# A change to a kernel

A Trainium2 kernel in Tile for eight cores. Each change is traced through the code before it is run; then its result is given, and at the end why.

## The inputs

From the reference program:

~~~python
D_MODEL = 1024
BATCH = 1
SEQ = 256
DEPTH = 1
RWKV_HEAD_DIM = 64
RWKV_DIM = D_MODEL // 2
RWKV_HEADS = RWKV_DIM // RWKV_HEAD_DIM
DECAY_RANK = 64
ICLR_RANK = 64
GATE_RANK = 128
GN_EPS = 64e-5
ATTN_HEAD_DIM = 64
ATTN_DIM = D_MODEL // 2
ATTN_HEADS = ATTN_DIM // ATTN_HEAD_DIM
MOBA_BLOCK = 256
MOBA_TOPK = 3
Q_BLOCK = 128
ROPE_THETA = 500000.0
ROPE_DIM = ATTN_HEAD_DIM // 4
NEG_INF = -1e30
N_BRANCHES = 2
N_EXPERTS = 32
TOP_K = 4
D_EXPERT = D_MODEL
SWIGLU_LIMIT = 7.0
SWIGLU_ALPHA = 1.702
EXPERT_ROW_BLOCK = 128
DEEPNORM_ALPHA = (2.0 * DEPTH) ** 0.25
DEEPNORM_BETA = (8.0 * DEPTH) ** -0.25
LN_EPS = 1e-5
RWKV_COLS = 3 * RWKV_DIM + DECAY_RANK + ICLR_RANK + GATE_RANK
ATTN_COLS = 3 * ATTN_DIM
GATE_COLS = N_BRANCHES * D_MODEL
IN_COLS = RWKV_COLS + ATTN_COLS + GATE_COLS
RWKV_SPLITS = (RWKV_DIM, 2 * RWKV_DIM, 3 * RWKV_DIM, 3 * RWKV_DIM + DECAY_RANK, 3 * RWKV_DIM + DECAY_RANK + ICLR_RANK)
kernel_name = 'rwkv7_moba_gated_hybrid_moe_block'
~~~

The reference program's inputs, by name, type and shape, before any split over the cores:

~~~text
x: bfloat16 [1, 256, 1024]
ln1_g: bfloat16 [1, 1024]
ln1_b: bfloat16 [1, 1024]
ln2_g: bfloat16 [1, 1024]
ln2_b: bfloat16 [1, 1024]
w_in: bfloat16 [1, 1024, 5376]
shift_mix: bfloat16 [1, 1792]
decay_w0: bfloat16 [1, 512]
decay_up: bfloat16 [1, 64, 512]
iclr_a0: bfloat16 [1, 512]
iclr_up: bfloat16 [1, 64, 512]
gate_up: bfloat16 [1, 128, 512]
k_k: bfloat16 [1, 512]
k_a: bfloat16 [1, 512]
r_k: bfloat16 [1, 8, 64]
gn_g: bfloat16 [1, 512]
gn_b: bfloat16 [1, 512]
w_branch_rwkv: bfloat16 [1, 512, 1024]
w_branch_attn: bfloat16 [1, 512, 1024]
w_out: bfloat16 [1, 1024, 1024]
router_w: bfloat16 [1, 1024, 32]
router_b: bfloat16 [1, 32]
expert_w_in: bfloat16 [1, 32, 1024, 2048]
expert_b_in: bfloat16 [1, 32, 2048]
expert_w_out: bfloat16 [1, 32, 1024, 1024]
expert_b_out: bfloat16 [1, 32, 1024]
~~~

## The kernel

This version passes the check below. Parts that the changes do not touch are left out, as marked.

~~~python
import contextlib
import math
import numpy as np
import ml_dtypes
import concourse.bass as bass
import concourse.tile as tile
from concourse import mybir
BF = mybir.dt.bfloat16
F32 = mybir.dt.float32
ACT = mybir.ActivationFunctionType
OP = mybir.AluOpType
AX = mybir.AxisListType
GROUPS = [list(range(8))]
SHARD = ("core_a", "core_b", "hbm")
ALPHA = 2.0 ** 0.25
LN_EPS = 1e-5
GN_EPS = 64e-5
EXPM05 = math.exp(-0.5)
CAP = 56
NA = 54
NB = 10
WINDOW = 4
def input_shard_spec():
# ... lines 24 to 41 left out
    }
def _bf(a):
    return np.ascontiguousarray(np.asarray(a, np.float32)).astype(ml_dtypes.bfloat16)
def _constants():
    i = np.arange(128)
    eye = np.eye(128)
    strict = (i[:, None] < i[None, :]).astype(np.float32)
    incl = (i[:, None] <= i[None, :]).astype(np.float32)
    def merge(h):
        t, s = i[:, None], i[None, :]
        return ((t // (2 * h) == s // (2 * h)) & (t % (2 * h) >= h) & (s % (2 * h) < h)).astype(np.float32)
    nm = [-merge(h) for h in (1, 2, 4, 8, 16, 32, 64)]
    inv = np.power(500000.0, -np.arange(0, 16, 2, dtype=np.float64) / 16)
    ang = np.arange(256)[None, :] * inv[:, None]
    cos = np.concatenate([np.cos(ang), np.cos(ang)], 0)
    sin = np.concatenate([-np.sin(ang), np.sin(ang)], 0)
    rope = np.concatenate([np.concatenate([0.125 * cos, 0.125 * sin], 1), np.concatenate([cos, sin], 1)], 0)
    perm = np.zeros((64, 64))
    for j in range(8):
        perm[j, j + 8] = 1
        perm[j + 8, j] = 1
    perm2 = np.zeros((128, 128))
    perm2[:64, :64] = perm
    perm2[64:, 64:] = perm
    iota = np.tile(np.where(np.arange(64) < CAP, np.arange(64) - 256, -1024)[None, :], (128, 1))
    tok = i[:, None] % 32 == i[None, :] % 32
    neg = np.where(i[None, :] <= i[:, None], 0.0, -1e30)
    def pack(items):
        cols, parts, off = {}, [], 0
        for name, a in items:
            cols[name] = (off, off + a.shape[1])
            off += a.shape[1]
            parts.append(np.asarray(a, np.float32))
        return np.concatenate(parts, 1), cols
    sel = np.zeros((128, 64))
    for r in range(8):
        for p in range(16):
            for h in range(2):
                sel[16 * r + p, 32 * h + 2 * p + h] = 1
    tb, cb = pack([("eye", eye), ("perm", perm2), ("neg", neg), ("iota", iota), ("sI", strict - 256 * eye), ("sel", sel)])
    t8, c8 = pack([("nm", np.concatenate(nm, 1)), ("strict", strict), ("incl", incl), ("tok", tok)])
    return _bf(tb), cb, np.ascontiguousarray(t8.astype(np.int8)), c8, _bf(rope)
def kernel(tc, ins, outs):
    nc = tc.nc
    out = outs[0]
    table, cols, table8, cols8, rope = _constants()
    const_d = nc.inline_tensor(table, name="ktable")
    const8_d = nc.inline_tensor(table8, name="ktable8")
    rope_d = nc.inline_tensor(rope, name="krope")
    ncols = table.shape[1]
    V, S, P, T = nc.vector, nc.scalar, nc.gpsimd, nc.tensor
    nosync = mybir.DependencyInfo(mybir.DependencyClass.NoSync, mybir.DependencyReason.DATA)
    sync_dep = mybir.DependencyInfo(mybir.DependencyClass.Sync, mybir.DependencyReason.DATA)
    p2 = None
    lo64, hi64, full = slice(0, 64), slice(64, 128), slice(0, 128)
    with contextlib.ExitStack() as top:
        cst = top.enter_context(tc.sbuf_pool(name="cst", bufs=1))
        wa = top.enter_context(tc.sbuf_pool(name="wa", bufs=NA))
        pay = cst.tile([128, 2, 102], F32, name="pay")
        pays = cst.tile([128, 8, 2, 102], F32, name="pays")
        ct = cst.tile([128, ncols], BF, name="ct")
        def C(name, rows=slice(0, 128)):
            a, b = cols[name]
            return ct[rows, a:b]
        ct8 = cst.tile([128, table8.shape[1]], mybir.dt.int8, name="ct8")
        def C8(name):
            a, b = cols8[name]
            return ct8[:, a:b]
        ident = C("eye")
        selh = C("sel").rearrange("p (h j) -> p h j", h=2)
        ones = cst.tile([128, 128], BF, name="ones")
        colsF = cst.tile([128, 96], F32, name="colsF")
        rw = cst.tile([128, 8, 32], BF, name="rw")
        rwo = cst.tile([128, 32], BF, name="rwo")
        lnq = cst.tile([4, 4, 256], BF, name="lnq")
        qsel = cst.tile([4, 128], BF, name="qsel")
        rbt = cst.tile([1, 32], BF, name="rbt")
        bout = cst.tile([4, 1024], BF, name="bout")
        l2 = cst.tile([128, 2, 256], BF, name="l2")
        l1r = cst.tile([128, 2, 256], BF, name="l1r")
        swc = cst.tile([128, 64], F32, name="swc")
        rwog = cst.tile([128, 32], BF, name="rwog")
        tokf = cst.tile([128, 128], F32, name="tokf")
        epsr = cst.tile([128, 2], F32, name="epsr")
        mhalf = cst.tile([128, 2], F32, name="mhalf")
# ... lines 127 to 131 left out
        for j in range(2):
# ... lines 133 to 140 left out
            else:
                for a in range(8):
                    for e in (2, 3):
                        order.append((1, e, a, 0))
        chain = []
        def stream(pool, tag, item):
            kind, e, a, b = item
            t = pool.tile([128, 1024], BF, name=tag, tag=tag)
            if kind == 0:
                w1[e][a][b] = t
                src = wi[e][128 * a:128 * a + 128, 1024 * b:1024 * b + 1024]
            elif e < 2:
                w2[e][a] = t
                src = wo[e][128 * a:128 * a + 128, :]
            else:
                q, fh = a // 2, a % 2
                w2[e][a] = t
                src = wo[e].rearrange("(k p) n -> p k n", p=128)[:, 4 * fh:4 * fh + 4, 256 * q:256 * q + 256]
            dst = t[:] if not (kind == 1 and e >= 2) else t[:].rearrange("p (k n) -> p k n", k=4)
            d = nc.sync.dma_start(out=dst, in_=src)
            if len(chain) >= WINDOW:
                tc.add_manual_dep(d.ins, chain[-WINDOW].ins.name, sync_dep, reason="window")
            chain.append(d)
        with contextlib.ExitStack() as ph1:
# ... lines 165 to 167 left out
            def ps(shape, dt=F32):
                return qa.tile(shape, dt, name="psa", tag="psa")
            def pt(shape, dt=F32):
                return qb.tile(shape, dt, name="psb", tag="psb")
            ya = p1.tile([128, 8, 256], BF, name="ya")
            ma = p1.tile([128, 8, 256], BF, name="ma")
            cc = ph1.enter_context(tc.collective(replica_groups=GROUPS, shared_outs=[ya[:], ma[:], pays[:]], sems=4))
            def allgather(i, dst, src, pat, sizes=None):
                cc.remote_dma_broadcast_einops(dst, src, remote_sem=cc.sems[i], repeat=pat, sizes=sizes)
                cc.wait_inc(cc.sems[i], 16, acquire=[dst])
            sm = ins["shift_mix"]
            R = p1.tile([16, 128], BF, name="R")
            xs = p1.tile([128, 2, 1024], BF, name="xs", tag="xs")
            win = p1.tile([128, 8, 896], BF, name="win")
            wv = ins["w_in"][0].rearrange("(k p) n -> p k n", p=128)
            dup = p1.tile([64, 64], BF, name="dup")
            iup = p1.tile([128, 64], BF, name="iup")
            gup = p1.tile([128, 64], BF, name="gup")
            cosb = p1.tile([128, 2, 256], BF, name="cosb")
            S.dma_start(out=ct[:, 0:128], in_=const_d[:, 0:128])
            V.memset(R[:], 0.0)
            for h in range(2):
                nc.sync.dma_start(out=xs[:, h, :], in_=ins["x"][0][128 * h:128 * h + 128, :])
            S.dma_start(out=R[0:2, :], in_=sm[0, 1536:1792].rearrange("(a b) -> a b", a=2))
            S.dma_start(out=R[5:6, 0:64], in_=ins["decay_w0"][0:1, :])
            S.dma_start(out=R[6:7, 0:64], in_=ins["iclr_a0"][0:1, :])
            S.dma_start(out=dup[:], in_=ins["decay_up"][0])
            S.dma_start(out=iup[64:128, :], in_=ins["iclr_up"][0])
            nc.sync.dma_start(out=win[:, :, 0:256], in_=wv[:, :, 1536:1792])
            pool_pid = nc.gpsimd.partition_id()
            smh = sm[0, 0:1536].rearrange("(a b) -> a b", a=3)
            P.dma_start(out=R[2:5, 0:64], in_=smh[:, bass.ds(pool_pid * 64, 64)])
            P.dma_start(out=R[2:5, 64:128], in_=smh[:, bass.ds(pool_pid * 64, 64)])
            P.dma_start(out=R[7:8, 0:64], in_=ins["k_k"][0:1, :])
            P.dma_start(out=R[8:9, 0:64], in_=ins["k_a"][0:1, :])
            P.dma_start(out=R[9:10, 0:64], in_=ins["r_k"][0])
            sp_pid = nc.sync.partition_id()
            def head_load(dst, base):
                nc.sync.dma_start(out=win[:, :, dst:dst + 64], in_=wv[:, :, bass.ds(sp_pid * 64 + base, 64)])
            head_load(256, 512)
            head_load(320, 0)
            nc.sync.dma_start(out=ct8[:], in_=const8_d[:, :])
            head_load(384, 1024)
            nc.sync.dma_start(out=ct[:, 128:], in_=const_d[:, 128:])
# ... lines 212 to 214 left out
            P.memset(ones[:], 1.0)
            P.memset(cosb[lo64, 0, :], 0.125)
            P.memset(cosb[hi64, 0, :], 1.0)
            P.memset(cosb[:, 1, :], 0.0)
            for j in range(2):
                P.dma_start(out=cosb[64 * j:64 * j + 16, :, :], in_=rope_d[16 * j:16 * j + 16, :].rearrange("p (a t) -> p a t", a=2))
            for j in range(2):
                nc.sync.dma_start(out=win[:, :, 640 + 128 * j:768 + 128 * j],
                                  in_=wv[:, :, bass.ds(sp_pid * 128 + (3328 + 1024 * j), 128)])
            P.dma_start(out=gup[:], in_=ins["gate_up"][0])
            gnr = p1.tile([128, 2, 64], BF, name="gnr")
            P.dma_start(out=gnr[:, 0, :], in_=ins["gn_g"][0].partition_broadcast(128))
            P.dma_start(out=gnr[:, 1, :], in_=ins["gn_b"][0].partition_broadcast(128))
            for i in range(NA):
                stream(wa, "w", order[i])
            dve_pid = nc.vector.partition_id()
            junk = p1.tile([128, 4], F32, name="junk")
            onesf = p1.tile([64, 128], F32, name="onesf")
            V.memset(onesf[:], 1.0)
            V.tensor_copy(junk[lo64, :], onesf[:, bass.ds(dve_pid * 4, 4)])
            sh = []
            for j in range(4):
                t = p1.tile([128, 256], F32, name=f"sh{j}")
                sh.append(t)
                P.memset(t[:, 0:1], 0.0)
            cs = p1.tile([64, 2, 129], F32, name="cs")
            P.memset(cs[:, :, 0:1], 0.0)
            P.memset(mhalf[:], -0.5)
            identF = p1.tile([128, 128], F32, name="identF")
            P.tensor_copy(identF[:], ident)
            xT = p1.tile([128, 8, 256], BF, name="xT", tag="xT")
# ... lines 246 to 252 left out
            cA = p1.tile([128, 16], F32, name="cA")
            V.tensor_copy(cA[:], rp1[:])
            dv = p1.tile([128, 10], F32, name="dv")
            V.tensor_scalar(dv[:, 0:5], cA[:, 0:5], -1.0, 1.0, OP.mult, OP.add)
            V.tensor_scalar(dv[:, 5:7], cA[:, 5:7], 0.5, None, OP.mult)
            V.tensor_scalar(dv[:, 7:8], cA[:, 8:9], 0.5, None, OP.mult)
            V.tensor_scalar(dv[:, 8:9], cA[:, 8:9], -0.5, 1.0, OP.mult, OP.add)
            rkcol = p1.tile([64, 1], BF, name="rkcol")
            V.tensor_copy(rkcol[:], cA[0:64, 9:10])
            def proj(alloc, lo, m):
                p = alloc([m, 256])
                for kk in range(8):
                    T.matmul(p[:], lhsT=win[:, kk, lo:lo + m], rhs=xT[:, kk, :], start=(kk == 0), stop=(kk == 7))
                return p
            def shift_a(p, rows, ci, t):
                S.activation(t[rows, 1:256], p[rows, 0:255], ACT.Copy, scale=cA[rows, ci:ci + 1])
            def shift_b(dst, p, rows, ci, t):
                return V.scalar_tensor_tensor(dst, p[rows, :], dv[rows, ci:ci + 1], t[rows, :], OP.mult, OP.add)
            ch = lambda a: a.rearrange("p (c t) -> p c t", c=2)
            pA = proj(ps, 0, 128)
            xwa = p1.tile([128, 256], F32, name="xwa")
            shift_a(pA, full, 0, sh[0])
            shift_b(xwa[:], pA, full, 0, sh[0])
            txw = p1.tile([64, 256], BF, name="txw")
            S.activation(txw[:], xwa[lo64, :], ACT.Tanh)
            pC = proj(ps, 256, 128)
            kf = p1.tile([64, 256], F32, name="kf")
            rf = p1.tile([64, 256], F32, name="rf")
            shift_a(pC, lo64, 3, sh[1])
            xa = p1.tile([128, 256], BF, name="xa")
            V.tensor_copy(xa[hi64, :], xwa[hi64, :])
            shift_b(kf[:], pC, lo64, 3, sh[1])
            sq = p1.tile([64, 256], BF, name="sq")
            S.activation(sq[:], kf[:], ACT.Square, scale=cA[lo64, 7:8])
# ... lines 287 to 290 left out
            thw = p1.tile([64, 256], F32, name="thw")
            S.activation(thw[:], pw[:], ACT.Tanh, bias=dv[lo64, 5:6], scale=0.5)
            tha = p1.tile([64, 256], F32, name="tha")
# ... lines 294 to 297 left out
            rn = p1.tile([128, 2], F32, name="rn")
# ... lines 299 to 302 left out
            Pd = p1.tile([64, 2, 129], F32, name="Pd")
            iP = p1.tile([64, 2, 129], F32, name="iP")
# ... lines 305 to 307 left out
            for c in range(2):
                T.matmul(rnp[:, c * 128:c * 128 + 128], lhsT=rn[:, c:c + 1].to_broadcast([128, 64]), rhs=identF[:], start=True, stop=True)
            kr = p1.tile([64, 256], F32, name="kr")
            V.scalar_tensor_tensor(kr[:], kf[:], cA[lo64, 7:8], rnp[:], OP.mult, OP.mult)
            t1 = p1.tile([64, 256], F32, name="t1")
            V.scalar_tensor_tensor(ch(t1[:]), ch(tha[:]), 1.0, iP[:, :, 1:129], OP.add, OP.mult)
            AR = p1.tile([64, 2, 2, 128], BF, name="AR")
            BK = p1.tile([64, 2, 256], BF, name="BK")
            V.scalar_tensor_tensor(BK[:, 0, :], kr[:], 0.5, t1[:], OP.mult, OP.mult)
            ar0 = V.tensor_tensor(AR[:, :, 0, :], ch(kr[:]), Pd[:, :, 0:128], OP.mult)
            fac = p1.tile([64, 256], F32, name="fac")
            P.tensor_scalar(fac[:], tha[:], dv[lo64, 7:8], dv[lo64, 8:9], OP.mult, OP.add)
            k2 = p1.tile([64, 256], F32, name="k2")
            P.tensor_tensor(k2[:], kf[:], fac[:], OP.mult)
            P.tensor_tensor(ch(BK[:, 1, :]), ch(k2[:]), iP[:, :, 1:129], OP.mult)
            shift_a(pC, hi64, 2, sh[1])
            shift_b(rf[:], pC, hi64, 2, sh[1])
            P.tensor_tensor(AR[:, :, 1, :], ch(rf[:]), Pd[:, :, 1:129], OP.mult)
            vf = p1.tile([64, 256], BF, name="vf")
            Vt = p1.tile([128, 2, 64], BF, name="Vt")
            NR = p1.tile([128, 2, 256], BF, name="NR")
            MRr = p1.tile([128, 2, 128], BF, name="MRr")
            tk = p1.tile([128, 3, 64], BF, name="tk")
            qk = p1.tile([128, 256], BF, name="qk")
            r1 = p1.tile([128, 256], F32, name="r1")
            r2 = p1.tile([128, 256], F32, name="r2")
            qT = p1.tile([64, 256], BF, name="qT")
            kT = p1.tile([64, 256], BF, name="kT")
            va = p1.tile([128, 2, 64], BF, name="va")
            xgs = p1.tile([128, 256], F32, name="xgs")
            sxg = p1.tile([128, 256], BF, name="sxg")
            Gg = p1.tile([128, 2, 64], F32, name="Gg")
            Hh = p1.tile([128, 2, 64], F32, name="Hh")
            rkp = p1.tile([64, 256], BF, name="rkp")
            rh = p1.tile([128, 2, 64], BF, name="rh")
            XAT = p1.tile([64, 128], BF, name="XAT")
            yta = p1.tile([128, 2, 64], BF, name="yta")
            yt = p1.tile([128, 2, 64], BF, name="yt")
            yS = p1.tile([128, 256], BF, name="yS")
            pD = proj(pt, 384, 64)
            shift_a(pD, lo64, 4, sh[2])
            def after(x, y):
                tc.add_manual_dep(x.ins, y.ins.name, nosync, reason="order")
            after(shift_b(vf[:], pD, lo64, 4, sh[2]), ar0)
            pE = proj(pt, 448, 128)
            S.copy(qk[:], pE[:])
            rot = pt([128, 256])
            T.matmul(rot[:], lhsT=C("perm"), rhs=qk[:], start=True, stop=True)
            P.tensor_tensor(r2[:], qk[:], cosb[:, 0, :], OP.mult)
            after(V.tensor_tensor(r1[:], rot[:], cosb[:, 1, :], OP.mult), ar0)
            P.tensor_tensor(qT[:], r1[lo64, :], r2[lo64, :], OP.add)
            after(V.tensor_tensor(kT[:], r1[hi64, :], r2[hi64, :], OP.add), ar0)
            vp = pt([128, 2, 64])
            for c in range(2):
                for kk in range(8):
                    T.matmul(vp[:, c, :], lhsT=xT[:, kk, c * 128:c * 128 + 128], rhs=win[:, kk, 576:640], start=(kk == 0), stop=(kk == 7))
            after(V.tensor_copy(va[:], vp[:]), ar0)
            def nmask(j):
                a = cols8["nm"][0] + 128 * j
                return ct8[:, a:a + 128]
            MT, XX = [None, None], [None, None]
            for c in range(2):
# ... lines 370 to 373 left out
                Wn = p1.tile([128, 128], BF, name="Wn", tag=f"Wn{c}", bufs=2)
                V.tensor_tensor(Wn[:], smp[:, 0:128], nmask(0), OP.mult)
                MT[c] = p1.tile([128, 128], BF, name="MT", tag=f"MT{c}")
# ... lines 377 to 382 left out
                XX[c] = p1.tile([128, 256], BF, name="XX", tag=f"XX{c}", bufs=2)
                S.copy(XX[c][:], xp[:])
            def level(lev):
                for c in range(2):
                    wp = ps([128, 128])
                    T.matmul(wp[:], lhsT=MT[c][:], rhs=XX[c][:, 0:128], start=True, stop=True)
                    Wn = p1.tile([128, 128], BF, name="Wn", tag=f"Wn{c}", bufs=2)
                    V.tensor_tensor(Wn[:], wp[:], nmask(lev), OP.mult)
                    nX = p1.tile([128, 256], BF, name="XX", tag=f"XX{c}", bufs=2)
                    xp = ps([128, 256])
                    if lev < 6:
                        T.matmul(xp[:], lhsT=ident, rhs=XX[c][:], start=True, stop=False)
                        T.matmul(xp[:, 0:128], lhsT=XX[c][:, 128:256], rhs=Wn[:], start=False, stop=False)
                        T.matmul(xp[:, 128:256], lhsT=Wn[:], rhs=XX[c][:, 128:256], start=False, stop=True)
                        S.copy(nX[:], xp[:])
                    else:
                        T.matmul(xp[:, 128:256], lhsT=ident, rhs=XX[c][:, 128:256], start=True, stop=False)
                        T.matmul(xp[:, 128:256], lhsT=Wn[:], rhs=XX[c][:, 128:256], start=False, stop=True)
                        S.copy(nX[:, 128:256], xp[:, 128:256])
                    XX[c] = nX
            for lev in range(1, 7):
                level(lev)
            a8, b8 = cols8["strict"][0], cols8["incl"][1]
            maskSI = ct8[:, a8:b8]
            for c in range(2):
                s1 = pt([128, 256])
                T.matmul(s1[:], lhsT=BK[:, 1, c * 128:c * 128 + 128], rhs=AR[:, c, :, :].rearrange("p a t -> p (a t)"), start=True, stop=True)
                V.tensor_tensor(NR[:, c, :], s1[:], maskSI, OP.mult)
            tp = pt([128, 5, 64], BF)
            for c in range(2):
                T.transpose(tp[:, c, :], vf[:, c * 128:c * 128 + 128], C("eye", lo64)[:, 0:64])
            for j in range(2):
                T.transpose(tp[:, 2 + j, :], BK[:, j, 0:128], C("eye", lo64)[:, 0:64])
# ... lines 416 to 418 left out
            for c in range(2):
                s2 = pt([128, 128])
                T.matmul(s2[:], lhsT=BK[:, 0, c * 128:c * 128 + 128], rhs=AR[:, c, 1, :], start=True, stop=True)
                V.tensor_tensor(MRr[:, c, :], s2[:], C8("incl"), OP.mult)
            rp = pt([128, 2, 64])
            for c in range(2):
                T.matmul(rp[:, c, :], lhsT=NR[:, c, 0:128], rhs=Vt[:, c, :], start=True, stop=True)
            V.tensor_copy(rh[:], rp[:])
            pB = proj(pt, 128, 128)
            shift_a(pB, full, 1, sh[3])
            shift_b(xgs[:], pB, full, 1, sh[3])
            S.activation(xgs[:], xgs[:], ACT.Tanh, scale=0.5)
            P.tensor_scalar(sxg[:], xgs[:], 0.5, 0.5, OP.mult, OP.add)
            P.tensor_tensor(rkp[:], rf[:], k2[:], OP.mult)
            gp = pt([128, 2, 65])
            for c in range(2):
                T.matmul(gp[:, c, 0:64], lhsT=sxg[:, c * 128:c * 128 + 128], rhs=gup[:], start=True, stop=True)
                T.matmul(gp[:, c, 64:65], lhsT=rkp[:, c * 128:c * 128 + 128], rhs=rkcol[:], start=True, stop=True)
            bs = p1.tile([128, 2], F32, name="bs")
# ... lines 438 to 443 left out
            for c in range(2):
# ... lines 445 to 448 left out
                mx = p1.tile([128, 1], F32, name="mx", tag=f"mx{c}")
                V.tensor_reduce(mx[:], sp_[:], AX.X, OP.max, negate=True)
                pr = p1.tile([128, 256], BF, name="pr", tag=f"pr{c}")
                sm2 = p1.tile([128, 1], F32, name="sm2", tag=f"sm2{c}")
# ... lines 453 to 455 left out
            for c in range(2):
# ... lines 457 to 461 left out
                pT = p1.tile([128, 256], BF, name="pT", tag=f"pT{c}")
# ... lines 463 to 474 left out
            U = p1.tile([128, 2, 64], BF, name="U")
            ST = p1.tile([64, 64], BF, name="ST")
            ve = p1.tile([128, 2], F32, name="ve")
            for c in range(2):
# ... lines 479 to 497 left out
                st6 = p1.tile([128, 6], F32, name="st6", tag=f"st6{c}")
                mv = p1.tile([128, 2], F32, name="mv", tag=f"mv{c}")
# ... lines 500 to 503 left out
                yn = p1.tile([128, 64], F32, name="yn", tag=f"yn{c}")
# ... lines 505 to 512 left out
            wbr = p1.tile([128, 8, 128], BF, name="wbr")
            wout = p1.tile([128, 8, 128], BF, name="wout")
            R2 = p1.tile([96, 128], BF, name="R2")
            xo1 = p1.tile([128, 2, 128], BF, name="xo1")
# ... lines 517 to 525 left out
            gb8 = p1.tile([128, 2, 8], BF, name="gb8")
# ... lines 527 to 534 left out
            u0 = p1.tile([128, 256], F32, name="u0")
            u1 = p1.tile([128, 256], F32, name="u1")
            sg = p1.tile([128, 2, 256], F32, name="sg")
# ... lines 538 to 545 left out
            mg = p1.tile([128, 256], BF, name="mg")
# ... lines 547 to 555 left out
            rwb = p1.tile([128, 8, 64], BF, name="rwb")
# ... lines 557 to 560 left out
            for kk in range(8):
                T.matmul(swp[:], lhsT=ones[:], rhs=rwb[:, kk, :], start=(kk == 0), stop=False)
            T.matmul(swp[:, 32:64], lhsT=ones[0:1, :], rhs=rbt[:], start=False, stop=True)
            V.tensor_copy(swc[:], swp[:])
            V.tensor_copy(qsel[:].rearrange("k (q i) -> k q i", q=4), ident[0:4, 0:4].unsqueeze(2).to_broadcast([4, 4, 32]))
            for a, t in enumerate((l1r, l2)):
                lp_ = pt([128, 512])
                T.matmul(lp_[:], lhsT=qsel[:], rhs=lnq[:, 2 * a:2 * a + 2, :].rearrange("q a f -> q (a f)"), start=True, stop=True)
                S.copy(t[:].rearrange("p a f -> p (a f)"), lp_[:])
            zown = pay[:, :, 0:64].bitcast(BF)
            zT = p1.tile([128, 256], BF, name="zT")
# ... lines 572 to 596 left out
        def ps(shape, dt=F32):
            return psum.tile(shape, dt, name="ps", tag="ps")
        def pb(shape, dt=F32):
            return psb.tile(shape, dt, name="pb", tag="pb")
        def py(shape, dt=F32):
            return psy.tile(shape, dt, name="py", tag="py")
# ... lines 603 to 606 left out
        mv = p2.tile([128, 2, 2], F32, name="mv2")
        rstd = p2.tile([128, 2], F32, name="rstd")
        nmr = p2.tile([128, 2], F32, name="nmr")
        nmu = p2.tile([128, 2], F32, name="nmu")
        lg = p2.tile([128, 2, 32], F32, name="lg")
        top8 = p2.tile([128, 2, 8], F32, name="top8")
        e4 = p2.tile([128, 2, 4], F32, name="e4")
        esum = p2.tile([128, 2], F32, name="esum")
        mo = p2.tile([128, 2, 4], BF, name="mo")
        eo = p2.tile([128, 2, 4], F32, name="eo")
        wo_ = p2.tile([128, 2, 4], F32, name="wo_")
        lgo = p2.tile([128, 2, 4], F32, name="lgo")
        lsum = p2.tile([128, 2, 32], F32, name="lsum")
# ... lines 620 to 640 left out
        ppS = p2.tile([128, 2, 4], F32, name="ppS")
        cmx = p2.tile([128, 1], F32, name="cmx")
        cmi = p2.tile([128, 1], mybir.dt.int32, name="cmi")
# ... lines 644 to 646 left out
        zn = p2.tile([128, 2, 8, 128], BF, name="zn")
# ... lines 648 to 651 left out
        G = p2.tile([128, 2, 4, 64], BF, name="G")
        Gw = p2.tile([128, 2, 4, 64], BF, name="Gw")
        for h in range(2):
            V.tensor_tensor(G[:, h, :, :], C("iota").unsqueeze(1).to_broadcast([128, 4, 64]), pp[:, h, :].unsqueeze(2).to_broadcast([128, 4, 64]), OP.is_equal)
        xgT = p2.tile([128, 8, 4 * CAP], BF, name="xgT")
# ... lines 657 to 666 left out
        def seq(m):
            if pe:
                tc.add_manual_dep(m.ins, pe[-1].ins.name, nosync, reason="pe order")
            pe.append(m)
        def w_in(e, b):
            sl = slice(CAP * e, CAP * e + CAP)
            hp = ps([128, 2, 4, CAP])
            for kk in range(8):
                for half in range(2):
                    for j in range(4):
                        f = 4 * b + j
                        T.matmul(hp[:, half, j, :], lhsT=w1[e][kk][half][:, f * 128:f * 128 + 128], rhs=xgT[:, kk, sl], start=(kk == 0 and half == 0 and j == 0), stop=(kk == 7 and half == 1 and j == 3))
            hps.append(hp)
            swiglu(e, b)
# ... lines 681 to 693 left out
        acts = [p2.tile([128, 8, CAP], BF, name="act", tag="act", bufs=2) for _ in range(4)]
        def swiglu(e, b):
# ... lines 696 to 700 left out
            gh = p2.tile([128, 4, CAP], F32, name="gh", tag="gh", bufs=2)
            lh = p2.tile([128, 4, CAP], F32, name="lh", tag="lh", bufs=2)
            th = p2.tile([128, 4, CAP], F32, name="th", tag="th", bufs=2)
# ... lines 704 to 723 left out
        GwT = p2.tile([128, 2, 256], BF, name="GwT")
        tp = py([128, 2, 256], BF)
        for j in range(2):
            for h in range(2):
                T.transpose(tp[:, j, h * 128:h * 128 + 128], Gw[:, h, 2 * j:2 * j + 2, :].rearrange("p e s -> p (e s)"), ident)
        S.copy(GwT[:], tp[:])
        P.tensor_scalar(tokf[:], C8("tok"), 1.0 / 1024.0, None, OP.mult)
        P.memset(epsr[:, 0:1], 0.0)
        P.memset(epsr[:, 1:2], LN_EPS)
        bsel = p2.tile([4, 256], BF, name="bsel")
        V.tensor_scalar(bsel[:].rearrange("k (e s) -> k e s", e=4), ident[0:4, 0:4].unsqueeze(2).to_broadcast([4, 4, 64]), 2.0, None, OP.mult)
        def bias(dst, j, lo, n):
            return T.matmul(dst, lhsT=bsel[:, 128 * j:128 * j + 128], rhs=bout[:, lo:lo + n], start=True, stop=False)
        rc = [p2.tile([128, 2, 256], BF, name=f"rc{q}") for q in range(4)]
        fall = p2.tile([128, 8, 256], BF, name="fall")
# ... lines 739 to 741 left out
        selz = p2.tile([128, 2, 32], BF, name="selz")
# ... lines 743 to 749 left out
        x1r = p2.tile([128, 256], F32, name="x1r")
        x1b = p2.tile([128, 256], BF, name="x1b")
        V.scalar_tensor_tensor(x1r[:], xr[:], ALPHA, l1r[:, 0, :], OP.mult, OP.mult)
        V.scalar_tensor_tensor(x1b[:], l1r[:, 1, :], ALPHA, x1r[:], OP.mult, OP.add)
        Y01 = p2.tile([128, 1024], BF, name="Y01")
# ... lines 755 to 765 left out
        O01 = p2.tile([128, 4, 2, 256], BF, name="O01")
# ... lines 767 to 771 left out
        E = mybir.EngineType
        w_in_stream(3)
        REST = 256 - CAP
        NC = -(-REST // CAP)
        raw = [wa.tile([128, 1024], BF, name="w", tag="w") for _ in range(4)]
        Gr = p2.tile([128, 2, REST], BF, name="Gr")
        Gwr = p2.tile([128, 2, REST], BF, name="Gwr")
        ppc = p2.tile([128, NC, 2], F32, name="ppc")
        xgr = p2.tile([128, 8, REST], BF, name="xgr")
        actr = p2.tile([128, 8, REST], BF, name="actr")
        ghr = p2.tile([128, REST], F32, name="ghr")
        lhr = p2.tile([128, REST], F32, name="lhr")
        thr = p2.tile([128, REST], F32, name="thr")
        bs2 = p2.tile([4, 128], BF, name="bs2")
        GwTr = p2.tile([128, 2, 256], BF, name="GwTr")
        Yr = p2.tile([128, 2, 256], BF, name="Yr")
        n0, n1 = min(128, REST), max(REST - 128, 0)
        Y3 = p2.tile([128, 1024], BF, name="Y3")
        def warm(n):
            wt = pb([128, 8 * CAP])
            for _ in range(n):
                seq(T.matmul(wt[:], lhsT=ident, rhs=xgT[:, 0:2, :].rearrange("p a b -> p (a b)"), start=True, stop=True))
        def quarter(q, yq, lo, ds_=(0, 1)):
            for f in range(lo, lo + 4):
                for d in ds_:
                    seq(T.matmul(yq[64 * d:64 * d + CAP, :], lhsT=acts[2 + d][:, f, :], rhs=w2[2 + d][2 * q + f // 4][:, 256 * (f % 4):256 * (f % 4) + 256], start=False, stop=(f == 7)))
# ... lines 798 to 802 left out
        E = mybir.EngineType
        cval = nc.values_load(cmi[0:1, 0:1], engines=(E.PE, E.Activation, E.DVE, E.Pool, E.SP), min_val=0, max_val=256)
        woe = p2.tile([128, 2], F32, name="woe")
        bce = p2.tile([128, 2, 1], F32, name="bce")
        boq = p2.tile([4, 256], BF, name="boq")
# ... lines 808 to 816 left out
                        V.tensor_scalar(Gr[:, h, CAP * c:CAP * c + n], C("iota")[:, 0:n], ppc[:, c, h:h + 1], None, OP.is_equal)
# ... lines 818 to 865 left out
        gatet = p2.tile([128, 2], F32, name="gatet")
        def finish(q, yq, op):
# ... lines 868 to 872 left out
            part = p2.tile([128, 2, 256], BF, name="part", tag=f"part{q}")
# ... lines 874 to 876 left out
            with contextlib.ExitStack() as late:
                if q < 2:
                    gate = P.memset(gatet[:, q:q + 1], 0.0)
                    tc.add_manual_dep(gate.ins, chain[-4].ins.name, sync_dep, reason="behind the weights")
# ... lines 881 to 883 left out
        def setup(q):
            if q:
                yq = py([128, 256])
                seq(bias(yq[:], 1, 256 * q, 256))
            else:
                yq = yq0
            op = [(pb if q == 2 else ps)([128, 256]) for _ in range(2)]
            for h in range(2):
                seq(T.matmul(op[h][:], lhsT=ident, rhs=O01[:, q, h, :], start=True, stop=False))
            return yq, op
# ... lines 894 to 907 left out
        def hot(n):
            for _ in range(n):
                seq(T.matmul(wt[:], lhsT=ident, rhs=xgT[:, 0:2, :].rearrange("p a b -> p (a b)"), start=True, stop=True))
# ... lines 911 to 918 left out
        q2 = p2.tile([128, 2], F32, name="q2")
        sqj = p2.tile([128, 256], F32, name="sqj")
# ... lines 921 to 925 left out
        fm = p2.tile([128, 4], F32, name="fm")
# ... lines 927 to 929 left out
        fo = p2.tile([128, 256], F32, name="fo")
        fb = p2.tile([128, 256], BF, name="fb")
# ... lines 932 to 941 left out
~~~

## The check

Each version is built for the chip and then run in the instruction-level simulator with its race detector on. The run must end, and the outputs must be finite and agree with the reference within bounds. A version can fail by a data race, a semaphore race, a deadlock, NaN or inf, wrong values, a read of memory that it has not written, or a refusal by the build. The simulator fills memory that was never written with NaN and refuses most reads of bytes that still belong to an earlier tile. Tile gives a tile its slot at its first write; tiles of one tag take their slots in the order in which the code first writes them, while other ready work may be reordered; a deadlock over slots is found when the kernel is built.

## Change 1, to the kernel above

~~~diff
--- before.py
+++ after.py
@@ -43,52 +43,16 @@
 def _bf(a):
     return np.ascontiguousarray(np.asarray(a, np.float32)).astype(ml_dtypes.bfloat16)
 def _constants():
-    i = np.arange(128)
-    eye = np.eye(128)
-    strict = (i[:, None] < i[None, :]).astype(np.float32)
-    incl = (i[:, None] <= i[None, :]).astype(np.float32)
-    def merge(h):
-        t, s = i[:, None], i[None, :]
-        return ((t // (2 * h) == s // (2 * h)) & (t % (2 * h) >= h) & (s % (2 * h) < h)).astype(np.float32)
-    nm = [-merge(h) for h in (1, 2, 4, 8, 16, 32, 64)]
     inv = np.power(500000.0, -np.arange(0, 16, 2, dtype=np.float64) / 16)
     ang = np.arange(256)[None, :] * inv[:, None]
     cos = np.concatenate([np.cos(ang), np.cos(ang)], 0)
     sin = np.concatenate([-np.sin(ang), np.sin(ang)], 0)
     rope = np.concatenate([np.concatenate([0.125 * cos, 0.125 * sin], 1), np.concatenate([cos, sin], 1)], 0)
-    perm = np.zeros((64, 64))
-    for j in range(8):
-        perm[j, j + 8] = 1
-        perm[j + 8, j] = 1
-    perm2 = np.zeros((128, 128))
-    perm2[:64, :64] = perm
-    perm2[64:, 64:] = perm
-    iota = np.tile(np.where(np.arange(64) < CAP, np.arange(64) - 256, -1024)[None, :], (128, 1))
-    tok = i[:, None] % 32 == i[None, :] % 32
-    neg = np.where(i[None, :] <= i[:, None], 0.0, -1e30)
-    def pack(items):
-        cols, parts, off = {}, [], 0
-        for name, a in items:
-            cols[name] = (off, off + a.shape[1])
-            off += a.shape[1]
-            parts.append(np.asarray(a, np.float32))
-        return np.concatenate(parts, 1), cols
-    sel = np.zeros((128, 64))
-    for r in range(8):
-        for p in range(16):
-            for h in range(2):
-                sel[16 * r + p, 32 * h + 2 * p + h] = 1
-    tb, cb = pack([("eye", eye), ("perm", perm2), ("neg", neg), ("iota", iota), ("sI", strict - 256 * eye), ("sel", sel)])
-    t8, c8 = pack([("nm", np.concatenate(nm, 1)), ("strict", strict), ("incl", incl), ("tok", tok)])
-    return _bf(tb), cb, np.ascontiguousarray(t8.astype(np.int8)), c8, _bf(rope)
+    return _bf(rope)
 def kernel(tc, ins, outs):
     nc = tc.nc
     out = outs[0]
-    table, cols, table8, cols8, rope = _constants()
-    const_d = nc.inline_tensor(table, name="ktable")
-    const8_d = nc.inline_tensor(table8, name="ktable8")
-    rope_d = nc.inline_tensor(rope, name="krope")
-    ncols = table.shape[1]
+    rope_d = nc.inline_tensor(_constants(), name="krope")
     V, S, P, T = nc.vector, nc.scalar, nc.gpsimd, nc.tensor
     nosync = mybir.DependencyInfo(mybir.DependencyClass.NoSync, mybir.DependencyReason.DATA)
     sync_dep = mybir.DependencyInfo(mybir.DependencyClass.Sync, mybir.DependencyReason.DATA)
@@ -99,17 +63,23 @@
         wa = top.enter_context(tc.sbuf_pool(name="wa", bufs=NA))
         pay = cst.tile([128, 2, 102], F32, name="pay")
         pays = cst.tile([128, 8, 2, 102], F32, name="pays")
-        ct = cst.tile([128, ncols], BF, name="ct")
+        tabs = {n: cst.tile([128, w], BF, name="t_" + n) for n, w in (("eye", 128), ("perm", 128), ("neg", 128), ("iota", 64), ("sI", 128), ("sel", 64))}
         def C(name, rows=slice(0, 128)):
-            a, b = cols[name]
-            return ct[rows, a:b]
-        ct8 = cst.tile([128, table8.shape[1]], mybir.dt.int8, name="ct8")
-        def C8(name):
-            a, b = cols8[name]
-            return ct8[:, a:b]
+            return tabs[name][rows, :]
+        ones = cst.tile([128, 128], BF, name="ones")
+        maskSI = cst.tile([128, 2, 128], mybir.dt.int8, name="maskSI")
+        nm = cst.tile([128, 7, 128], mybir.dt.int8, name="nm")
+        nmr_ = cst.tile([128, 64], F32, name="nmr_")
+        e32 = cst.tile([128, 32], F32, name="e32")
         ident = C("eye")
         selh = C("sel").rearrange("p (h j) -> p h j", h=2)
-        ones = cst.tile([128, 128], BF, name="ones")
+        V.memset(ident, 0.0)
+        R = cst.tile([16, 128], BF, name="R")
+        V.memset(R[:], 0.0)
+        Rk = cst.tile([16, 64], BF, name="Rk")
+        V.memset(Rk[:], 0.0)
+        V.memset(ones[:], 1.0)
+        P.affine_select(out=ident, in_=ident, compare_op=OP.not_equal, fill=1.0, base=0, pattern=[[-1, 128]], channel_multiplier=1)
         colsF = cst.tile([128, 96], F32, name="colsF")
         rw = cst.tile([128, 8, 32], BF, name="rw")
         rwo = cst.tile([128, 32], BF, name="rwo")
@@ -143,6 +113,10 @@
                     for e in (2, 3):
                         order.append((1, e, a, 0))
         chain = []
+        def windowed(d):
+            if len(chain) >= WINDOW:
+                tc.add_manual_dep(d.ins, chain[-WINDOW].ins.name, sync_dep, reason="window")
+            chain.append(d)
         def stream(pool, tag, item):
             kind, e, a, b = item
             t = pool.tile([128, 1024], BF, name=tag, tag=tag)
@@ -157,10 +131,7 @@
                 w2[e][a] = t
                 src = wo[e].rearrange("(k p) n -> p k n", p=128)[:, 4 * fh:4 * fh + 4, 256 * q:256 * q + 256]
             dst = t[:] if not (kind == 1 and e >= 2) else t[:].rearrange("p (k n) -> p k n", k=4)
-            d = nc.sync.dma_start(out=dst, in_=src)
-            if len(chain) >= WINDOW:
-                tc.add_manual_dep(d.ins, chain[-WINDOW].ins.name, sync_dep, reason="window")
-            chain.append(d)
+            windowed(nc.sync.dma_start(out=dst, in_=src))
         with contextlib.ExitStack() as ph1:
             p1 = ph1.enter_context(tc.sbuf_pool(name="p1", bufs=1))
             qa = ph1.enter_context(tc.psum_pool(name="qa", bufs=5))
@@ -176,7 +147,7 @@
                 cc.remote_dma_broadcast_einops(dst, src, remote_sem=cc.sems[i], repeat=pat, sizes=sizes)
                 cc.wait_inc(cc.sems[i], 16, acquire=[dst])
             sm = ins["shift_mix"]
-            R = p1.tile([16, 128], BF, name="R")
+            junk2 = p1.tile([1, 4], F32, name="junk2")
             xs = p1.tile([128, 2, 1024], BF, name="xs", tag="xs")
             win = p1.tile([128, 8, 896], BF, name="win")
             wv = ins["w_in"][0].rearrange("(k p) n -> p k n", p=128)
@@ -184,12 +155,11 @@
             iup = p1.tile([128, 64], BF, name="iup")
             gup = p1.tile([128, 64], BF, name="gup")
             cosb = p1.tile([128, 2, 256], BF, name="cosb")
-            S.dma_start(out=ct[:, 0:128], in_=const_d[:, 0:128])
-            V.memset(R[:], 0.0)
             for h in range(2):
                 nc.sync.dma_start(out=xs[:, h, :], in_=ins["x"][0][128 * h:128 * h + 128, :])
             S.dma_start(out=R[0:2, :], in_=sm[0, 1536:1792].rearrange("(a b) -> a b", a=2))
             S.dma_start(out=R[5:6, 0:64], in_=ins["decay_w0"][0:1, :])
+            S.activation(junk2[:], ones[0:1, 0:4], ACT.Tanh)
             S.dma_start(out=R[6:7, 0:64], in_=ins["iclr_a0"][0:1, :])
             S.dma_start(out=dup[:], in_=ins["decay_up"][0])
             S.dma_start(out=iup[64:128, :], in_=ins["iclr_up"][0])
@@ -198,40 +168,55 @@
             smh = sm[0, 0:1536].rearrange("(a b) -> a b", a=3)
             P.dma_start(out=R[2:5, 0:64], in_=smh[:, bass.ds(pool_pid * 64, 64)])
             P.dma_start(out=R[2:5, 64:128], in_=smh[:, bass.ds(pool_pid * 64, 64)])
-            P.dma_start(out=R[7:8, 0:64], in_=ins["k_k"][0:1, :])
-            P.dma_start(out=R[8:9, 0:64], in_=ins["k_a"][0:1, :])
-            P.dma_start(out=R[9:10, 0:64], in_=ins["r_k"][0])
+            P.dma_start(out=Rk[0:1, :], in_=ins["k_k"][0:1, :])
+            P.dma_start(out=Rk[1:2, :], in_=ins["k_a"][0:1, :])
+            P.dma_start(out=Rk[2:3, :], in_=ins["r_k"][0])
             sp_pid = nc.sync.partition_id()
             def head_load(dst, base):
-                nc.sync.dma_start(out=win[:, :, dst:dst + 64], in_=wv[:, :, bass.ds(sp_pid * 64 + base, 64)])
+                windowed(nc.sync.dma_start(out=win[:, :, dst:dst + 64], in_=wv[:, :, bass.ds(sp_pid * 64 + base, 64)]))
             head_load(256, 512)
             head_load(320, 0)
-            nc.sync.dma_start(out=ct8[:], in_=const8_d[:, :])
             head_load(384, 1024)
-            nc.sync.dma_start(out=ct[:, 128:], in_=const_d[:, 128:])
             head_load(448, 1792)
             head_load(512, 2304)
             head_load(576, 2816)
-            P.memset(ones[:], 1.0)
+            P.affine_select(out=maskSI[:, 0, :], in_=ones[:], compare_op=OP.is_gt, fill=0.0, base=0, pattern=[[1, 128]], channel_multiplier=-1)
+            P.affine_select(out=maskSI[:, 1, :], in_=ones[:], compare_op=OP.is_ge, fill=0.0, base=0, pattern=[[1, 128]], channel_multiplier=-1)
             P.memset(cosb[lo64, 0, :], 0.125)
             P.memset(cosb[hi64, 0, :], 1.0)
             P.memset(cosb[:, 1, :], 0.0)
             for j in range(2):
                 P.dma_start(out=cosb[64 * j:64 * j + 16, :, :], in_=rope_d[16 * j:16 * j + 16, :].rearrange("p (a t) -> p a t", a=2))
-            for j in range(2):
-                nc.sync.dma_start(out=win[:, :, 640 + 128 * j:768 + 128 * j],
-                                  in_=wv[:, :, bass.ds(sp_pid * 128 + (3328 + 1024 * j), 128)])
             P.dma_start(out=gup[:], in_=ins["gate_up"][0])
             gnr = p1.tile([128, 2, 64], BF, name="gnr")
-            P.dma_start(out=gnr[:, 0, :], in_=ins["gn_g"][0].partition_broadcast(128))
-            P.dma_start(out=gnr[:, 1, :], in_=ins["gn_b"][0].partition_broadcast(128))
+            gnrow = p1.tile([1, 128], BF, name="gnrow")
+            P.dma_start(out=gnrow[:, 0:64], in_=ins["gn_g"][0:1, :])
+            P.dma_start(out=gnrow[:, 64:128], in_=ins["gn_b"][0:1, :])
             for i in range(NA):
+                if i == 4:
+                    for j in range(2):
+                        windowed(nc.sync.dma_start(out=win[:, :, 640 + 128 * j:768 + 128 * j],
+                                                   in_=wv[:, :, bass.ds(sp_pid * 128 + (3328 + 1024 * j), 128)]))
                 stream(wa, "w", order[i])
             dve_pid = nc.vector.partition_id()
             junk = p1.tile([128, 4], F32, name="junk")
             onesf = p1.tile([64, 128], F32, name="onesf")
             V.memset(onesf[:], 1.0)
             V.tensor_copy(junk[lo64, :], onesf[:, bass.ds(dve_pid * 4, 4)])
+            V.memset(C("perm"), 0.0)
+            V.memset(nm[:], 0.0)
+            pv = C("perm").rearrange("p (b c a j) -> p b c a j", b=2, c=4, a=2)
+            iv = ident.rearrange("p (b c a j) -> p b c a j", b=2, c=4, a=2)
+            for a in range(2):
+                V.tensor_copy(pv[:, :, 0, a, :], iv[:, :, 0, 1 - a, :])
+            for j in range(7):
+                h, nb = 1 << j, 64 >> j
+                if j:
+                    upper = nmr_[:, 0:nb]
+                    V.tensor_reduce(upper, ident.rearrange("p (b u w) -> p b u w", b=nb, u=2)[:, :, 1, :], AX.X, OP.add)
+                else:
+                    upper = ident.rearrange("p (b u) -> p b u", u=2)[:, :, 1]
+                V.tensor_scalar(nm[:, j, :].rearrange("p (b u w) -> p b u w", b=nb, u=2)[:, :, 0, :], upper.unsqueeze(2).to_broadcast([128, nb, h]), -1.0, None, OP.mult)
             sh = []
             for j in range(4):
                 t = p1.tile([128, 256], F32, name=f"sh{j}")
@@ -255,10 +240,15 @@
             dv = p1.tile([128, 10], F32, name="dv")
             V.tensor_scalar(dv[:, 0:5], cA[:, 0:5], -1.0, 1.0, OP.mult, OP.add)
             V.tensor_scalar(dv[:, 5:7], cA[:, 5:7], 0.5, None, OP.mult)
-            V.tensor_scalar(dv[:, 7:8], cA[:, 8:9], 0.5, None, OP.mult)
-            V.tensor_scalar(dv[:, 8:9], cA[:, 8:9], -0.5, 1.0, OP.mult, OP.add)
+            rk1 = pt([64, 16], BF)
+            T.transpose(rk1[:], Rk[:], C("eye", slice(0, 16))[:, 0:16])
+            cB = p1.tile([64, 4], F32, name="cB")
+            dB = p1.tile([64, 2], F32, name="dB")
+            V.tensor_copy(cB[:], rk1[:, 0:4])
+            V.tensor_scalar(dB[:, 0:1], cB[:, 1:2], 0.5, None, OP.mult)
+            V.tensor_scalar(dB[:, 1:2], cB[:, 1:2], -0.5, 1.0, OP.mult, OP.add)
             rkcol = p1.tile([64, 1], BF, name="rkcol")
-            V.tensor_copy(rkcol[:], cA[0:64, 9:10])
+            V.tensor_copy(rkcol[:], cB[:, 2:3])
             def proj(alloc, lo, m):
                 p = alloc([m, 256])
                 for kk in range(8):
@@ -283,7 +273,7 @@
             V.tensor_copy(xa[hi64, :], xwa[hi64, :])
             shift_b(kf[:], pC, lo64, 3, sh[1])
             sq = p1.tile([64, 256], BF, name="sq")
-            S.activation(sq[:], kf[:], ACT.Square, scale=cA[lo64, 7:8])
+            S.activation(sq[:], kf[:], ACT.Square, scale=cB[:, 0:1])
             pw = ps([64, 256])
             T.matmul(pw[:], lhsT=dup[:], rhs=txw[:], start=True, stop=True)
             pa = ps([64, 256])
@@ -308,7 +298,7 @@
             for c in range(2):
                 T.matmul(rnp[:, c * 128:c * 128 + 128], lhsT=rn[:, c:c + 1].to_broadcast([128, 64]), rhs=identF[:], start=True, stop=True)
             kr = p1.tile([64, 256], F32, name="kr")
-            V.scalar_tensor_tensor(kr[:], kf[:], cA[lo64, 7:8], rnp[:], OP.mult, OP.mult)
+            V.scalar_tensor_tensor(kr[:], kf[:], cB[:, 0:1], rnp[:], OP.mult, OP.mult)
             t1 = p1.tile([64, 256], F32, name="t1")
             V.scalar_tensor_tensor(ch(t1[:]), ch(tha[:]), 1.0, iP[:, :, 1:129], OP.add, OP.mult)
             AR = p1.tile([64, 2, 2, 128], BF, name="AR")
@@ -316,13 +306,13 @@
             V.scalar_tensor_tensor(BK[:, 0, :], kr[:], 0.5, t1[:], OP.mult, OP.mult)
             ar0 = V.tensor_tensor(AR[:, :, 0, :], ch(kr[:]), Pd[:, :, 0:128], OP.mult)
             fac = p1.tile([64, 256], F32, name="fac")
-            P.tensor_scalar(fac[:], tha[:], dv[lo64, 7:8], dv[lo64, 8:9], OP.mult, OP.add)
+            P.tensor_scalar(fac[:], tha[:], dB[:, 0:1], dB[:, 1:2], OP.mult, OP.add)
             k2 = p1.tile([64, 256], F32, name="k2")
             P.tensor_tensor(k2[:], kf[:], fac[:], OP.mult)
             P.tensor_tensor(ch(BK[:, 1, :]), ch(k2[:]), iP[:, :, 1:129], OP.mult)
             shift_a(pC, hi64, 2, sh[1])
             shift_b(rf[:], pC, hi64, 2, sh[1])
-            P.tensor_tensor(AR[:, :, 1, :], ch(rf[:]), Pd[:, :, 1:129], OP.mult)
+            ar1 = P.tensor_tensor(AR[:, :, 1, :], ch(rf[:]), Pd[:, :, 1:129], OP.mult)
             vf = p1.tile([64, 256], BF, name="vf")
             Vt = p1.tile([128, 2, 64], BF, name="Vt")
             NR = p1.tile([128, 2, 256], BF, name="NR")
@@ -353,7 +343,7 @@
             S.copy(qk[:], pE[:])
             rot = pt([128, 256])
             T.matmul(rot[:], lhsT=C("perm"), rhs=qk[:], start=True, stop=True)
-            P.tensor_tensor(r2[:], qk[:], cosb[:, 0, :], OP.mult)
+            after(P.tensor_tensor(r2[:], qk[:], cosb[:, 0, :], OP.mult), ar1)
             after(V.tensor_tensor(r1[:], rot[:], cosb[:, 1, :], OP.mult), ar0)
             P.tensor_tensor(qT[:], r1[lo64, :], r2[lo64, :], OP.add)
             after(V.tensor_tensor(kT[:], r1[hi64, :], r2[hi64, :], OP.add), ar0)
@@ -363,8 +353,7 @@
                     T.matmul(vp[:, c, :], lhsT=xT[:, kk, c * 128:c * 128 + 128], rhs=win[:, kk, 576:640], start=(kk == 0), stop=(kk == 7))
             after(V.tensor_copy(va[:], vp[:]), ar0)
             def nmask(j):
-                a = cols8["nm"][0] + 128 * j
-                return ct8[:, a:a + 128]
+                return nm[:, j, :]
             MT, XX = [None, None], [None, None]
             for c in range(2):
                 bs_ = BK[:, 0, c * 128:c * 128 + 128]
@@ -402,12 +391,15 @@
                     XX[c] = nX
             for lev in range(1, 7):
                 level(lev)
-            a8, b8 = cols8["strict"][0], cols8["incl"][1]
-            maskSI = ct8[:, a8:b8]
+            P.memset(C("neg"), 0.0)
+            P.affine_select(out=C("neg"), in_=C("neg"), compare_op=OP.is_ge, fill=-1e30, base=0, pattern=[[-1, 128]], channel_multiplier=1)
+            P.iota(C("iota"), pattern=[[1, 64]], base=-256, channel_multiplier=0, allow_small_or_imprecise_dtypes=True)
+            P.memset(C("iota")[:, CAP:64], -1024.0)
+            P.memset(C("sel"), 0.0)
             for c in range(2):
                 s1 = pt([128, 256])
                 T.matmul(s1[:], lhsT=BK[:, 1, c * 128:c * 128 + 128], rhs=AR[:, c, :, :].rearrange("p a t -> p (a t)"), start=True, stop=True)
-                V.tensor_tensor(NR[:, c, :], s1[:], maskSI, OP.mult)
+                V.tensor_tensor(NR[:, c, :], s1[:], maskSI[:].rearrange("p a t -> p (a t)"), OP.mult)
             tp = pt([128, 5, 64], BF)
             for c in range(2):
                 T.transpose(tp[:, c, :], vf[:, c * 128:c * 128 + 128], C("eye", lo64)[:, 0:64])
@@ -419,7 +411,7 @@
             for c in range(2):
                 s2 = pt([128, 128])
                 T.matmul(s2[:], lhsT=BK[:, 0, c * 128:c * 128 + 128], rhs=AR[:, c, 1, :], start=True, stop=True)
-                V.tensor_tensor(MRr[:, c, :], s2[:], C8("incl"), OP.mult)
+                V.tensor_tensor(MRr[:, c, :], s2[:], maskSI[:, 1, :], OP.mult)
             rp = pt([128, 2, 64])
             for c in range(2):
                 T.matmul(rp[:, c, :], lhsT=NR[:, c, 0:128], rhs=Vt[:, c, :], start=True, stop=True)
@@ -430,6 +422,9 @@
             S.activation(xgs[:], xgs[:], ACT.Tanh, scale=0.5)
             P.tensor_scalar(sxg[:], xgs[:], 0.5, 0.5, OP.mult, OP.add)
             P.tensor_tensor(rkp[:], rf[:], k2[:], OP.mult)
+            gnp = pt([128, 128])
+            T.matmul(gnp[:], lhsT=ones[0:1, :], rhs=gnrow[:], start=True, stop=True)
+            S.copy(gnr[:].rearrange("p a f -> p (a f)"), gnp[:])
             gp = pt([128, 2, 65])
             for c in range(2):
                 T.matmul(gp[:, c, 0:64], lhsT=sxg[:, c * 128:c * 128 + 128], rhs=gup[:], start=True, stop=True)
@@ -562,6 +557,7 @@
                 T.matmul(swp[:], lhsT=ones[:], rhs=rwb[:, kk, :], start=(kk == 0), stop=False)
             T.matmul(swp[:, 32:64], lhsT=ones[0:1, :], rhs=rbt[:], start=False, stop=True)
             V.tensor_copy(swc[:], swp[:])
+            V.scalar_tensor_tensor(C("sI"), ident, -256.0, maskSI[:, 0, :], OP.mult, OP.add)
             V.tensor_copy(qsel[:].rearrange("k (q i) -> k q i", q=4), ident[0:4, 0:4].unsqueeze(2).to_broadcast([4, 4, 32]))
             for a, t in enumerate((l1r, l2)):
                 lp_ = pt([128, 512])
@@ -727,7 +723,10 @@
             for h in range(2):
                 T.transpose(tp[:, j, h * 128:h * 128 + 128], Gw[:, h, 2 * j:2 * j + 2, :].rearrange("p e s -> p (e s)"), ident)
         S.copy(GwT[:], tp[:])
-        P.tensor_scalar(tokf[:], C8("tok"), 1.0 / 1024.0, None, OP.mult)
+        V.tensor_reduce(e32[:], ident.rearrange("p (b j) -> p j b", b=4), AX.X, OP.add)
+        P.tensor_scalar(tokf[:].rearrange("p (b j) -> p b j", b=4), e32[:].unsqueeze(1).to_broadcast([128, 4, 32]), 1.0 / 1024.0, None, OP.mult)
+        for h in range(2):
+            V.tensor_tensor(selh[:, h, :].rearrange("p (i h) -> p h i", h=2)[:, h, :], e32[:, 0:16], e32[:, 16:32], OP.add)
         P.memset(epsr[:, 0:1], 0.0)
         P.memset(epsr[:, 1:2], LN_EPS)
         bsel = p2.tile([4, 256], BF, name="bsel")
~~~

### Trace

1. The diff, in order.
 - `_constants` keeps only rope; `const_d` and `const8_d` go.
 - `ct` becomes six `tabs` tiles. `ct8` becomes `maskSI` [128,2,128] and `nm` [128,7,128], both int8. New: `nmr_`, `e32`, `R` (moved to cst), `Rk`.
 - `ident`, `R`, `Rk` and `ones` are memset on Vector; an `affine_select` builds `ident`.
 - `windowed` is factored out and also covers `head_load` and the two 128-column `win` loads, which move to `i == 4`.
 - `k_k`, `k_a`, `r_k` go to `Rk`; `gnr` comes from `gnrow` through a matmul; `junk2` is new.
 - `maskSI`, `perm`, `nm`, `neg`, `iota`, `sel`, `sI` and `tokf` are computed on chip.
 - `rk1` and `gnp` are new tiles of tag psb; `cB`/`dB` replace columns of `cA`/`dv`.
 - `r2` gains an order edge behind `ar1`.

2. `ident`. Vector writes zeros, then Pool evaluates p − col: where it is not 0 the input 0 stays, where it is 0 the fill 1.0 lands. Row 5 gets its 1 at column 5. Does Pool wait for Vector? The tile is the same, so Tile adds the wait, and readers such as `identF` follow by the same tracking. The 128 ones are the old eye.

3. `maskSI`. Plane 0: col − p > 0 keeps `ones`, so (p=0, col=0) is 0 and (0,1) is 1: the old `strict`. Plane 1 uses >= 0: the old `incl`. The old slice ran from strict to incl, which were adjacent, so the flattened [128,256] has the same layout. `ones` is memset earlier on Vector. The operands are SBUF, which Pool may access.

4. `perm`. `(b c a j)` has j = 8, since 2·4·2·8 = 128. The write `pv[:, :, 0, a, :]` from `iv[:, :, 0, 1 - a, :]` gives column 64b+8a+j a one at row 64b+8(1−a)+j. Column 0 gets row 8, column 8 gets row 0, column 64 gets row 72, as in `perm2`. Other columns keep the memset zero, which precedes the copies on the same tile.

5. `nm`, old value −merge(h)[t,s].
 - j=0: h=1, nb=64; `upper` is the odd columns of `ident`, so upper[t,b]=1 for t=2b+1, and column 2b gets −1. Right.
 - j=3: h=8, nb=8; the reduce sums 8 columns of each upper half into `nmr_[:, 0:8]`, giving 1 where t is in the upper half of block b; the 8 lower-half columns get −1. Right.
 - j=6: nb=1, h=64; rows 64–127 give −1 on columns 0–63. Right.
 - Could the next trip overwrite `nmr_` before it is read? Both instructions are on Vector and the overlap is tracked by Tile, so the write follows the read. The widest use is 32 of 64 columns. The sum goes to F32, which answers the low-precision check, and −1 and 0 fit int8.

6. `neg`, `iota`, `sel`. The first keeps 0 where p − col >= 0 and fills −1e30 above the diagonal: the old table. The iota is −256 to −193, integers of magnitude at most 256, exact in bf16; columns 56 to 63 become −1024, as before. The printed uses of `iota` come after. Is `neg` read before this point? The attention loop whose scores end in `mx` is the natural reader and comes later in the code; its mask line is left out.

7. `e32`, `tokf`, `sel`. The reduce over b of `ident` in `p j b` gives 1 where p % 32 == j. Broadcast over four blocks it is `tok`, scaled by 1/1024. For `sel`, column 2i+h of half h gets e32[:, i] + e32[:, 16+i], which is 1 where p % 16 == i. The old `sel[16r+p, 32h+2p+h]` is exactly that: row 37 has p=5, so column 10 in half 0 and 43 overall in half 1. The rest keeps zero from `P.memset(C("sel"), 0.0)`. Is `selh` read before these writes? `selz` is allocated just after them; its writer is left out, so no guess is made. `e32` is 128 bytes, and both tensor inputs start at partition 0.

8. `sI`: ident·(−256) + strict equals the old `strict - 256 * eye`. It is written at the end of the router weights, after both inputs exist. No printed line reads it; the routing prefix is left out.

9. `Rk`. It is zeroed [16,64], then rows 0, 1 and 2 are loaded. The transpose takes [16,64] with a 16×16 corner of `ident` into bf16 [64,16], which is the input dtype. The `cB` columns are k_k, k_a, r_k and 0. `dB` repeats the old formulas with column 1: 0.5·k_a and 1−0.5·k_a. Does anything still read `dv` 7 or 8? `fac` moved; the printed `thw` line uses `dv[lo64, 5:6]`. `cA` columns 7 to 9 now hold zeros from R's memset rather than unwritten bytes. `cB` has 64 partitions from 0, which match `kf` and `tha`.

10. `gnr`. `gnrow` [1,128] is filled by two 64-column DMAs. lhsT `ones[0:1, :]` [1,128] by rhs [1,128] gives [128,128] F32, 512 bytes of a bank. A product with 1.0 is exact, so the bf16 copy returns the broadcast values. The write precedes the printed allocation of `yn`.

11. Could the two extra psb tiles deadlock? `rk1` is drained by `V.tensor_copy(cB[:], ...)` at once, needing only `Rk` and `ident`. `gnp` takes its slot between `pB` and `gp`, and is drained by one Scalar copy. `pB`'s readers `shift_a` and `shift_b` need neither `gnp` nor `gp`. No wait leads back.

12. The window. The six head loads enter `chain` first; the fifth waits on the first and so on, always on an earlier SP DMA. At i=4 the chain has 10 entries; the two `win` loads wait on entries 6 and 7, both weights. The first 54 weights hold 54 distinct slots, so no weight in front of them needs a compute release. The Trainium skill's DMA page says that queue order is not completion order, but these edges are Sync dependencies and readers of `win` have their own. The late `chain[-4]` is relative and still names a weight.

13. `after(r2, ar1)`: both are on Pool. `ar1` needs `rf` and `Pd`; neither depends on `qk` or `r2`. No cycle. `junk2` reads written `ones` and has no reader.

14. Space: cst gains about 640 bytes per partition (R 256, Rk 128, `nmr_` 256, `e32` 128, int8 tables −128). p1 loses R and gains `gnrow` and some small columns. The total cannot be formed from the printed lines, and the growth is small.

15. Weighing: every rebuilt table matches its numpy original, and every printed read has a writer ahead of it. The riskiest new access is the late fill of `sel`, closed as far as printed by the memset and the two `tensor_tensor` writes ahead of `selz`. Residual doubt lies with unseen readers and with the builder's taste for bf16-to-int8 `affine_select`. The forecast is a pass.

Verdict before the run: it passes the check (chance of passing: 83 in 100).

### Result

The version passed the check.

## Why change 1 passed

A near version read memory that it had not written, or went out of bounds:

~~~text
concourse.bass_interp.WorkerFailure: Worker process crashed during simulation: 1 (exit code 1), 2 (exit code 1), 3 (exit code 1), 4 (exit code 1), 5 (exit code 1), 6 (exit code 1), 7 (exit code 1), 8 (exit code 1)
Worker 1 raised RuntimeError: Attempt to read data for sbuf tensor ones_116 (id: 18) accessed memory that's uninitialized
(The other workers' errors are in this exception's `raised`, and on stderr.)
~~~

From that version to this one (the hunks that bear on the fault; 11 others are left out):

~~~diff
--- before.py
+++ after.py
@@ -67,4 +67,5 @@
         def C(name, rows=slice(0, 128)):
             return tabs[name][rows, :]
+        ones = cst.tile([128, 128], BF, name="ones")
         maskSI = cst.tile([128, 2, 128], mybir.dt.int8, name="maskSI")
         nm = cst.tile([128, 7, 128], mybir.dt.int8, name="nm")
@@ -74,6 +75,10 @@
         selh = C("sel").rearrange("p (h j) -> p h j", h=2)
         V.memset(ident, 0.0)
+        R = cst.tile([16, 128], BF, name="R")
+        V.memset(R[:], 0.0)
+        Rk = cst.tile([16, 64], BF, name="Rk")
+        V.memset(Rk[:], 0.0)
+        V.memset(ones[:], 1.0)
         P.affine_select(out=ident, in_=ident, compare_op=OP.not_equal, fill=1.0, base=0, pattern=[[-1, 128]], channel_multiplier=1)
-        ones = cst.tile([128, 128], BF, name="ones")
         colsF = cst.tile([128, 96], F32, name="colsF")
         rw = cst.tile([128, 8, 32], BF, name="rw")
@@ -142,5 +148,5 @@
                 cc.wait_inc(cc.sems[i], 16, acquire=[dst])
             sm = ins["shift_mix"]
-            R = p1.tile([16, 128], BF, name="R")
+            junk2 = p1.tile([1, 4], F32, name="junk2")
             xs = p1.tile([128, 2, 1024], BF, name="xs", tag="xs")
             win = p1.tile([128, 8, 896], BF, name="win")
@@ -150,9 +156,9 @@
             gup = p1.tile([128, 64], BF, name="gup")
             cosb = p1.tile([128, 2, 256], BF, name="cosb")
-            V.memset(R[:], 0.0)
             for h in range(2):
                 nc.sync.dma_start(out=xs[:, h, :], in_=ins["x"][0][128 * h:128 * h + 128, :])
             S.dma_start(out=R[0:2, :], in_=sm[0, 1536:1792].rearrange("(a b) -> a b", a=2))
             S.dma_start(out=R[5:6, 0:64], in_=ins["decay_w0"][0:1, :])
+            S.activation(junk2[:], ones[0:1, 0:4], ACT.Tanh)
             S.dma_start(out=R[6:7, 0:64], in_=ins["iclr_a0"][0:1, :])
             S.dma_start(out=dup[:], in_=ins["decay_up"][0])
@@ -197,5 +204,4 @@
             V.memset(onesf[:], 1.0)
             V.tensor_copy(junk[lo64, :], onesf[:, bass.ds(dve_pid * 4, 4)])
-            V.memset(ones[:], 1.0)
             V.memset(C("perm"), 0.0)
             V.memset(nm[:], 0.0)
~~~

The easiest place to break was `ones`, which gains an early reader and feeds the masks. The rule, from the message, is that a Pool or Scalar read like those of `ones` here, of SBUF bytes that no earlier traced instruction wrote, is refused; Tile's tracking can order a read only behind a write already traced.

In the near version `V.memset(ones[:], 1.0)` stood after `V.tensor_copy(junk[lo64, :], onesf[:, bass.ds(dve_pid * 4, 4)])`. The two Pool lines that fill `maskSI` with `in_=ones[:]` come earlier in the code, and `P.memset(ones[:], 1.0)`, which had stood just in front of them, was gone. So they would read `ones` unwritten: "Attempt to read data for sbuf tensor ones_116 ... uninitialized". The message names the tensor but no instruction; the `maskSI` fills are the likely reader, since they are the printed reads ahead of that memset.

Here the memset stands beside those of `ident`, `R` and `Rk`, ahead of both `maskSI` fills and of the new `S.activation(junk2[:], ones[0:1, 0:4], ACT.Tanh)`. Vector writes and Pool and Scalar read, so Tile adds the waits. The constants then carry the old tables' values, and the run agrees with the reference.

On a chip. No chip run of this version is shown, and a pass in the simulator leaves that open.

The trace in hindsight. The forecast was right. Step 3 decided it: "`ones` is memset earlier on Vector" is the line whose position the near version had wrong; step 13 closed the `junk2` read the same way. Step 15 instead named the fill of `sel` as riskiest.

Step 14 is right that "cst gains about 640 bytes": R 256, `Rk` 128, `nmr_` 256 and `e32` 128 make 768; the int8 tables go from 10·128 = 1280 bytes (7 `nm`, strict, incl, tok) to 9·128 = 1152, so the net is 640 and that figure holds. The bf16 tables stay at 640 columns. 

Steps 6, 7 and 8 rested on left-out readers of `neg`, `sel` and `sI`. The run settles those, the bf16-to-int8 `affine_select` and the space that step 14 could not total.

To carry over. When a constant's memset is moved or its engine changed, list every read of that tile in code order, including new mask builders, and check that the memset is traced ahead of the first one.
